# A change to a kernel

A Trainium2 kernel in raw Bass. Each change is traced through the code before it is run; then its result is given, and at the end why.

## The inputs

From the reference program:

~~~python
D_MODEL = 1024
BATCH = 1
SEQ = 256
DEPTH = 1
DA_HEADS = 8
DA_HEAD_DIM = 64
DA_V_DIM = 2 * DA_HEAD_DIM
DA_QK_W = DA_HEADS * 2 * DA_HEAD_DIM
DA_V_W = DA_HEADS * DA_V_DIM
Q_BLOCK = 128
DIL_PAIRS = ((128, 1), (512, 4), (2048, 16))
DIL_HEADS_PER_GROUP = 4
DIL_HEADS = DIL_HEADS_PER_GROUP * len(DIL_PAIRS)
DIL_HEAD_DIM = 64
DIL_W = DIL_HEADS * DIL_HEAD_DIM
DIL_OUT_W = DIL_HEADS_PER_GROUP * DIL_HEAD_DIM
N_BRANCH = 2
IN_COLS = 2 * DA_QK_W + DA_V_W + 3 * DIL_W + N_BRANCH * D_MODEL
ROPE_THETA = 500000.0
ROT_DIM = 16
D_FF = 2816
EPS = 1e-6
NEG = -1e30
N_META = 16
D_HY = 512
HY_GROUPS = 8
HY_SHORT = 3
HY_EMB = 33
HY_BANDS = (HY_EMB - 1) // 2
HY_FFN = 64
HY_TARGET = 1e-2
HY_DECAY_HI = 0.3
HY_DECAY_LO = 1.5
D_RG = 1024
RG_HEADS = 8
RG_HEAD_DIM = D_RG // RG_HEADS
RG_CONV = 4
RG_C = 8.0
PEER_HEADS = 8
N_KEYS = 128
N_EXPERTS = N_KEYS * N_KEYS
D_KEY = 256
D_HALF = D_KEY // 2
PEER_TOPK = 16
PEER_CHUNK = 16
D_IN = 3 * D_HY + 2 * D_RG + 2 * D_MODEL
def setup_inputs(seed=0):
    out = dict(first_inputs(seed))
    for name, value in second_inputs(seed + 1).items():
        if name != "x":
            out[name + "_2"] = value
    return out
def setup_inputs(seed=0):
    import zlib
    import numpy as np
    out = dict(_drawn_inputs(seed))
    spreads = {}
    factors = {'g_final_2': 8.287,
     'g_mix_2': 2.815,
     'b_gate_2': 7.675,
     'hy_conv_b_2': 2.895,
     'hy_b1_2': 2.889,
     'hy_freq_2': 8.0,
     'rg_gate_b_2': 27.47,
     'g_ffn_2': 30.728,
     'rg_conv_b_2': 6.03}
    for name, (base, spread) in spreads.items():
        noise = np.random.default_rng([zlib.crc32(name.encode()), seed]).standard_normal(out[name].shape)
        drawn = base * np.exp(spread * noise) if base else spread * noise
        out[name] = __import__('jax').numpy.asarray(drawn.astype(out[name].dtype))
    for name, factor in factors.items():
        out[name] = (out[name] * factor).astype(out[name].dtype)
    return out
~~~

## The kernel

This version passes the check below. Parts that the changes do not touch are left out, as marked.

~~~python
import math
from contextlib import ExitStack
import numpy as np
import concourse.bass as bass
from concourse import mybir
F32 = mybir.dt.float32
F32R = mybir.dt.float32r
I32 = mybir.dt.int32
U32 = mybir.dt.uint32
ALU = mybir.AluOpType
ACT = mybir.ActivationFunctionType
AX = mybir.AxisListType
P = 128
D = 1024
KT = D // P
T = 256
NM = 16
L = T + NM
# ... lines 19 to 21 left out
DA_H = 8
DH = 64
DIL = ((1, 64), (4, 64), (16, 64))
DIL_H = 4
# ... lines 26 to 28 left out
LAMBDA_INIT = 0.8 - 0.6 * math.exp(0.0)
HY = 512
HYT = HY // P
HB = 16
FW = 64
RT = D // P
RG_C = 8.0
# ... lines 36 to 48 left out
START, N_CHUNKS = {}, 0
for _name, _n in STAGES:
    START[_name] = N_CHUNKS
# ... lines 52 to 60 left out
COL, N_COLS = {}, 0
for _name, _n in COLUMNS:
    COL[_name] = N_COLS
    N_COLS += _n
LT = [(0, P), (P, P), (2 * P, NM)]
# ... lines 66 to 73 left out
def build(nc, x_d, meta_d, pos_d, stream_d, cols_d, w1_d, w2_d, w3_d, zt_d, decay_d, dft_d, idft_d, mask_d, sq_d, out_d):
    with ExitStack() as ctx:
# ... lines 76 to 81 left out
        def sem(name):
            return ctx.enter_context(nc.semaphore(name))
# ... lines 84 to 87 left out
        cols = sb("cols", [P, N_COLS])
        square = sb("square", [P, 3, P])
        ident, swap, ones = square[:, 0, :], square[:, 1, :], square[:, 2, :]
        stat = sb("stat", [P, 2, L])
        var, std, rstd = stat[:, 0, :], stat[:, 0, :], stat[:, 1, :]
        small = sb("small", [P, 256])
        arena = sb("arena", [P, NK * T])
# ... lines 95 to 100 left out
        ps = ctx.enter_context(nc.psum_tensor("ps", [P, 8, 512], F32))
# ... lines 102 to 114 left out
        def col(name, n=0):
            at = COL[name] + n
# ... lines 117 to 120 left out
        kre, kim = s.take(3, HY), s.take(3, HY)
        dft = s.take(3, 2, L)
        idft = s.take(3, 2, T)
# ... lines 124 to 136 left out
        zt, w1, w2, w3 = s.take(L), s.take(FW), s.take(FW), s.take(2 * HY)
        arg, turn, hdn = s.take(L), s.take(L), s.take(L)
        decay = s.take(3, 2, HY)
        kfb, ksum, kdif = s.take(2, HY), s.take(3, HY), s.take(3, HY)
        s = Space(arena)
        rope_c, rope_s = s.take(T), s.take(T)
        posi = s.take(T)
# ... lines 144 to 149 left out
        sg = s.take(16, T)
# ... lines 151 to 172 left out
        vt = sq[:, :, :].rearrange("p a b -> p (a b)")[:, 0:3 * HY].rearrange("p (a b) -> p a b", a=3)
# ... lines 174 to 188 left out
        landed = [sem(f"landed{i}") for i in range(NS)]
        chunk_done = sem("chunk_done")
        expert_landed = [sem(f"expert_landed{i}") for i in range(NX)]
        hi_ready = sem("hi_ready")
# ... lines 193 to 198 stand in the diff
        dve_step = sem("dve_step")
        act_step = sem("act_step")
        sq_ready, ssq_ready, var_ready, std_ready = sem("sq_ready"), sem("ssq_ready"), sem("var_ready"), sem("std_ready")
        h_ready, x_ready = sem("h_ready"), sem("x_ready")
        flt_pe, flt_arg, flt_sin, flt_k = sem("flt_pe"), sem("flt_arg"), sem("flt_sin"), sem("flt_k")
        lam_prod, lam_sum, lam_exp = sem("lam_prod"), sem("lam_sum"), sem("lam_exp")
        rope_arg, rope_sin = sem("rope_arg"), sem("rope_sin")
        silu_ready, act_ready = sem("silu_ready"), sem("act_ready")
        act_gated, act_hi = sem("act_gated"), sem("act_hi")
        raw_copied, swapped, qk_ready = sem("raw_copied"), sem("swapped"), sem("qk_ready")
        v_copied, gate_copied = sem("v_copied"), sem("gate_copied")
        da_scores, da_nbias, da_exp, da_mixed = sem("da_scores"), sem("da_nbias"), sem("da_exp"), sem("da_mixed")
        da_turned, da_tcopied, da_out, ot_ready = sem("da_turned"), sem("da_tcopied"), sem("da_out"), sem("ot_ready")
        dl_scores, dl_nbias, dl_exp, dl_prob = sem("dl_scores"), sem("dl_nbias"), sem("dl_exp"), sem("dl_prob")
        dl_turned, dl_tcopied, dl_out, od_ready = sem("dl_turned"), sem("dl_tcopied"), sem("dl_out"), sem("od_ready")
        sub_sq, sub_sum, sub_var, sub_std, oa_ready = sem("sub_sq"), sem("sub_sum"), sem("sub_var"), sem("sub_std"), sem("oa_ready")
        sg_ready, merged_ready = sem("sg_ready"), sem("merged_ready")
        in2_copied, hy_conv, rg_conv, vx_ready = sem("in2_copied"), sem("hy_conv"), sem("rg_conv"), sem("vx_ready")
        vt_turned, vt_ready, spec_ready, ys_ready = sem("vt_turned"), sem("vt_ready"), sem("spec_ready"), sem("ys_ready")
        conv_out, hy_ready = sem("conv_out"), sem("hy_ready")
        rg_gated, rg_tanh, rg_den, rg_sqrt, rg_ready, decay_ready = (
            sem("rg_gated"), sem("rg_tanh"), sem("rg_den"), sem("rg_sqrt"), sem("rg_ready"), sem("decay_ready"))
        merged2_ready = sem("merged2_ready")
        lam_e, sp_ready = sem("lam_e"), sem("sp_ready")
        pq_copied, sc_out, sc_copied = sem("pq_copied"), sem("sc_out"), sem("sc_copied")
        cv_ready, ce_ready, ew_ready, ew_turned, ewt_ready = (
            sem("cv_ready"), sem("ce_ready"), sem("ew_ready"), sem("ew_turned"), sem("ewt_ready"))
# ... lines 226 to 232 stand in the diff
            return buf[:, k, NM:L]
        def ffn_up(base, j):
            return base + (1 if j == 0 else 3 * j)
# ... lines 236 to 244 left out
        def tmp_spec(fn, n):
            return rgx[0:fn, :, :].rearrange("p a b -> p (a b)")[:, n * HY:(n + 1) * HY]
# ... lines 247 to 250 left out
        def gl_tile(pe, tile, m):
            pe.wait_ge(in2_copied, 5 * RT + RT + m - 1)
            tile(START["gl"] + m, ps[:, 4 + m % 2, 0:T], lambda k: real(h, k)).then_inc(chunk_done, 1)
        block = ctx.enter_context(nc.Block())
        @block.sync
        def _(sp):
            sp.dma_start(x[:, :, NM:L], x_d).then_inc(loaded_x, 16)
# ... lines 258 to 293 left out
            sp.dma_start(out_d, h[:, :, NM:L]).then_inc(stored, 16)
            sp.wait_ge(stored, 16)
        @block.gpsimd
        def _(pool):
            def lo(r, done, made, slot, split):
# ... lines 299 to 301 left out
                nc.gpsimd.tensor_tensor(split[r % NW][1], ring[:, slot, :], split[r % NW][0].bitcast(F32), ALU.subtract).then_inc(lo_up, 1)
# ... lines 303 to 309 left out
            nc.gpsimd.memset(hdn[64:65, :], 1.0).then_inc(iota_ready, 1)
            pool.wait_ge(iota_ready, 1)
# ... lines 312 to 315 left out
            nc.gpsimd.iota(iota, pattern=[[1, NK]], base=0, channel_multiplier=0, allow_small_or_imprecise_dtypes=True).then_inc(iota_ready, 1)
            pool.wait_ge(iota_ready, 2)
            nc.gpsimd.iota(io16, pattern=[[1, TOPK]], base=0, channel_multiplier=0, allow_small_or_imprecise_dtypes=True).then_inc(iota_ready, 1)
            pool.wait_ge(iota_ready, 3)
# ... lines 320 to 326 left out
            def down(e, i=0, step=0):
# ... lines 328 to 331 left out
                nc.gpsimd.tensor_tensor(peer_w[r % NW][1], ring[:, r % NX, :], peer_w[r % NW][0].bitcast(F32), ALU.subtract).then_inc(lo_down, 1)
# ... lines 333 to 346 left out
        def _(act_e):
            steps = [0]
            def link(ins):
                steps[0] += 1
# ... lines 351 to 367 stand in the diff
                for k in range(KT):
                    A(sq[:, k, 0:w], src(k), ACT.Square).then_inc(sq_ready, 1)
            def root(n, w):
                act_e.wait_ge(var_ready, n + 1)
                A(std[:, 0:w], var[:, 0:w], ACT.Sqrt).then_inc(std_ready, 1)
            def ffn_hi(f, base, r, i=None):
# ... lines 374 to 378 left out
                A(ffn_w[r % NW][0], ring[:, c % NS, :], ACT.Copy).then_inc(hi_ready, 1)
            def input_hi(n, ready, dst):
                for k in range(KT):
                    act_e.wait_ge(h_ready, ready + k + 1)
                    A(dst[:, k, 0:T], real(h, k), ACT.Copy).then_inc(h_hi, 1)
            act_e.wait_ge(loaded_x, 16)
            squares(0, lambda k: real(x, k), T)
            root(0, T)
# ... lines 387 to 402 stand in the diff
                    A(silu[:, buf, :], ps[:, 4 + buf, 0:T], ACT.Silu).then_inc(silu_ready, 1)
                ffn_hi(f, base, 3)
                if f:
# ... lines 406 to 420 left out
            act_e.wait_ge(chunk_done, START["qk"])
            squares(1, acc, T)
            root(1, T)
# ... lines 424 to 434 stand in the diff
            def da_exps(hd):
                act_e.wait_ge(da_nbias, hd + 1)
                if hd >= 2:
                    act_e.wait_ge(da_mixed, 2 * (hd - 1))
                for c in range(2):
                    for q in range(2):
                        A(da_p[:, hd % 2, 2 * c + q, :], ps[:, 2 * (hd % 2) + c, q * T:(q + 1) * T], ACT.Exp,
                          bias=small[:, 64 + 8 * (hd % 2) + 2 * c + q:65 + 8 * (hd % 2) + 2 * c + q], scale=DH ** -0.5,
# ... lines 443 to 472 stand in the diff
            act_e.wait_ge(sub_sum, 1)
            act_e.wait_ge(merged_ready, KT)
            for r in range(NW):
# ... lines 476 to 480 left out
            squares(4, lambda k: real(x, k), T)
# ... lines 482 to 488 left out
            act_e.wait_ge(loaded_const, 16 * N_CONST)
            squares(6, lambda k: x[:, k, :], L)
            root(6, L)
            for n in range(RT):
                act_e.wait_ge(chunk_done, START["rgx"] + n + 1)
                A(rgx[:, n, :], ps[:, 4 + n % 2, 0:L], ACT.Copy).then_inc(in2_copied, 1)
            for d in range(2):
                w = L if d == 0 else T
                for g, buf in ((0, r_g), (1, i_g)):
                    for t in range(RT):
                        n = (2 * d + g) * RT + t
                        act_e.wait_ge(rg_gated, n + 1)
                        A(buf[d][:, t, :], ps[:, 4 + n % 2, 0:w], ACT.Sigmoid, bias=col("rg_gate_b_2", n)).then_inc(in2_copied, 1)
            for n in range(3):
                act_e.wait_ge(vt_turned, n + 1)
                A(vt[0:LT[n][1], n, :], ps[0:LT[n][1], n, :], ACT.Copy).then_inc(vt_ready, 1)
            act_e.wait_ge(sp_ready, 2)
            act_e.wait_ge(in2_copied, RT + 4 * RT)
            for d in range(2):
                for t in range(RT):
                    A(m_g[d][:, t, :], r_g[d][:, t, :], ACT.Tanh, scale=small[:, 160 + 8 * d + t:161 + 8 * d + t]).then_inc(rg_tanh, 1)
            act_e.wait_ge(rg_tanh, 2 * RT)
            for d in range(2):
                for t in range(RT):
                    A(r_g[d][:, t, :], r_g[d][:, t, :], ACT.Exp, scale=small[:, 176 + 8 * d + t:177 + 8 * d + t]).then_inc(decay_ready, 1)
            for n in range(RT):
                act_e.wait_ge(chunk_done, START["rgg"] + n + 1)
                A(gg[:, n, :], ps[:, 4 + n % 2, 0:T], ACT.Gelu_apprx_tanh).then_inc(in2_copied, 1)
            for d in range(2):
                act_e.wait_ge(rg_den, d + 1)
                A(m_g[d][:, :, :], m_g[d][:, :, :], ACT.Sqrt).then_inc(rg_sqrt, 1)
            for n in range(16):
                act_e.wait_ge(chunk_done, START["gl"] + n + 1)
                A(sgl[:, n, :], ps[:, 4 + n % 2, 0:T], ACT.Sigmoid, bias=col("b_gate_2", n)).then_inc(in2_copied, 1)
# ... lines 523 to 527 left out
            for n in range(16):
                act_e.wait_ge(chunk_done, START["wq"] + n + 1)
                A(pq[:, n, :], ps[:, 4 + n % 2, 0:T], ACT.Copy).then_inc(pq_copied, 1)
            for b in range(8):
                act_e.wait_ge(sc_out, b + 1)
                A(sc[:, b // 4, 4 * (b % 4):4 * (b % 4) + 4, :].rearrange("p a b -> p (a b)"), ps[:, b, :], ACT.Copy).then_inc(sc_copied, 1)
            base = START["experts"]
            def expert_hi(r, i=0, step=0):
# ... lines 536 to 539 left out
                A(peer_w[r % NW][0], ring[:, r % NX, :], ACT.Copy).then_inc(hi_ready, 1)
# ... lines 541 to 561 left out
            def gates_out(q, i=0, step=0):
                act_e.wait_ge(g_token, i * step + (q + 1) if step else q + 1)
                t = bass.ds(i * (4 * step) + 4 * q, 4) if step else slice(4 * q, 4 * q + 4)
                A(gates_all[:, NA:NK, t], ps[:, 4 + q % 4, :].rearrange("p (t e) -> p e t", t=4)[:, NA:NK, :], ACT.Copy).then_inc(g_copied, 1)
# ... lines 566 to 579 left out
            def expert(done, buf):
                act_e.wait_ge(chunk_done, done)
                A(ge_p[:, buf, :], ps[:, 4 + buf, 0:T], ACT.Gelu_apprx_tanh).then_inc(gelu_ready, 1)
# ... lines 583 to 596 left out
        def _(dve):
            steps = [0]
            V = nc.vector
            def link(ins):
                steps[0] += 1
                ins.then_inc(dve_step, 1)
                dve.wait_ge(dve_step, steps[0])
            def mean_square(n, w, width=D, half=False):
                dve.wait_ge(ssq_ready, n + 1)
                f = 4.0 if half else 1.0
                V.tensor_scalar(var[:, 0:w], ps[:, 6, 0:w], f / width, f * EPS, ALU.mult, ALU.add).then_inc(var_ready, 1)
                dve.wait_ge(std_ready, n + 1)
                link(V.reciprocal(rstd[:, 0:w], std[:, 0:w]))
            def norm_in(n, name, src, dst, w):
                mean_square(n, w)
                for k in range(KT):
                    V.scalar_tensor_tensor(dst(k), src(k), col(name, k), rstd[:, 0:w], ALU.mult, ALU.mult).then_inc(h_ready, 1)
            def norm_out(n, name, half):
                mean_square(n, T, half=half)
                for k in range(KT):
                    link(V.scalar_tensor_tensor(h[:, k, 0:T], acc(k), col(name, k), rstd[:, 0:T], ALU.mult, ALU.mult))
                    V.tensor_tensor(real(x, k), real(x, k), h[:, k, 0:T], ALU.add).then_inc(x_ready, 1)
            def reduce_angle(a, q):
                link(V.tensor_scalar(q, a, 1.0 / TWO_PI, ROUND, ALU.mult, ALU.add))
                link(V.tensor_scalar(q, q, -ROUND, None, ALU.add))
                link(V.scalar_tensor_tensor(a, q, -PI1, a, ALU.mult, ALU.add))
                link(V.scalar_tensor_tensor(a, q, -PI2, a, ALU.mult, ALU.add))
                link(V.scalar_tensor_tensor(a, q, -PI3, a, ALU.mult, ALU.add))
                return V.tensor_scalar(a, a, PI_IN, -PI_IN, ALU.min, ALU.max)
            def split_gated(buf, src, split, n):
                dve.wait_ge(act_gated, n)
                V.tensor_copy(split[0][:, buf, :], src[:, buf, :]).then_inc(act_hi, 1)
                dve.wait_ge(act_hi, n)
                return V.tensor_tensor(split[1][:, buf, :], src[:, buf, :], split[0][:, buf, :].bitcast(F32), ALU.subtract)
            def input_lo(n, split):
                for k in range(KT):
                    dve.wait_ge(h_hi, n * KT + k + 1)
                    V.tensor_tensor(split[1][:, k, :], real(h, k), split[0][:, k, :].bitcast(F32), ALU.subtract).then_inc(h_lo, 1)
# ... lines 635 to 641 stand in the diff
            link(V.tensor_copy(ang, posi.bitcast(I32)))
            link(V.tensor_scalar(ang, ang, col("rope_inv"), None, ALU.mult))
            link(reduce_angle(ang, angq))
# ... lines 645 to 687 stand in the diff
                    dve.wait_ge(silu_ready, n)
                    V.tensor_tensor(act[:, buf, :], silu[:, buf, :], ps[:, 4 + buf, T:2 * T], ALU.mult).then_inc(act_gated, 1)
                    split_gated(buf, act, ffn_act, n).then_inc(act_ready, 1)
                one(f * FT + 1, 0)
# ... lines 692 to 697 left out
                        dve.wait_ge(chunk_done, i * 6 + (base + 3 * m - 1))
                        one(i * 2 + (f * FT + m + 1), m % 2)
                r = 3 * FT - 1
                down_lo(r, hi + r, (base + r) % NS, ffn_w)
# ... lines 702 to 707 stand in the diff
                link(V.tensor_tensor(rot[:, 0, :], ps[:, 6 + n % 2, 0:T], rope_s, ALU.mult))
# ... lines 709 to 714 stand in the diff
                V.tensor_copy(vd[:, b // 2, c0:c0 + cn], ps[:, 4 + b, 0:cn]).then_inc(v_copied, 1)
            def da_max(hd):
                dve.wait_ge(da_scores, hd + 1)
                o = 8 * (hd % 2)
                link(V.tensor_reduce(small[:, 48 + o:52 + o], ps[:, 2 * (hd % 2):2 * (hd % 2) + 2, :].rearrange("p c (q k) -> p c q k", q=2), AX.X, ALU.max, negate=True))
                V.tensor_scalar(small[:, 64 + o:68 + o], small[:, 48 + o:52 + o], DH ** -0.5, None, ALU.mult).then_inc(da_nbias, 1)
            def da_mix(hd):
                dve.wait_ge(da_exp, 4 * (hd + 1))
                o = 80 + 8 * (hd % 2)
                link(V.reciprocal(small[:, o:o + 4], small[:, o:o + 4]))
                link(V.tensor_scalar(small[:, o + 2:o + 4], small[:, o + 2:o + 4], small[:, 7:8], None, ALU.mult))
                if hd >= 2:
                    dve.wait_ge(da_turned, hd - 1)
                for q in range(2):
                    link(V.tensor_scalar(da_t[:, q, :], da_p[:, hd % 2, 2 + q, :], small[:, o + 2 + q:o + 3 + q], None, ALU.mult))
                    V.scalar_tensor_tensor(da_a[:, hd % 2, q, :], da_p[:, hd % 2, q, :], small[:, o + q:o + q + 1], da_t[:, q, :], ALU.mult, ALU.add).then_inc(da_mixed, 1)
# ... lines 731 to 734 left out
            for hd in range(DA_H):
# ... lines 736 to 741 left out
            dve.wait_ge(da_mixed, 2 * DA_H)
            dve.wait_ge(loaded_mask, 16)
            for j in range(DIL_H):
# ... lines 745 to 751 left out
                V.tensor_scalar(small[:, 100:102], small[:, 98:100], DH ** -0.5, None, ALU.mult).then_inc(dl_nbias, 1)
                dve.wait_ge(dl_exp, 2 * (j + 1))
                link(V.reciprocal(small[:, 106:108], small[:, 104:106]))
                for q in range(2):
                    V.tensor_scalar(dl_p[:, :, q, :], dl_p[:, :, q, :], small[:, 106 + q:107 + q], None, ALU.mult).then_inc(dl_prob, 1)
# ... lines 757 to 761 left out
            V.tensor_scalar(srstd[:, :, :], ps[:, 0:4, :].rearrange("p b (n t) -> p (b n) t", t=T), f / P, f * EPS, ALU.mult, ALU.add).then_inc(sub_var, 1)
# ... lines 763 to 768 left out
            for n in range(KT):
# ... lines 770 to 772 left out
                V.tensor_tensor(merged[:, n, :], rot[:, 0, :], rot[:, 1, :], ALU.add).then_inc(merged_ready, 1)
# ... lines 774 to 780 left out
            for n in range(RT):
                dve.wait_ge(in2_copied, n + 1)
                for d in range(2):
                    w = [col("rg_conv_w_2", (4 * d + j) * RT + n) for j in range(4)]
                    dst = xc[d][:, n, :]
                    src = rgx[:, n, :] if d == 0 else rgx[:, n, NM:L]
# ... lines 787 to 795 left out
            for n in range(12):
                dve.wait_ge(chunk_done, START["hyena"] + n + 1)
                src = ps[:, 4 + n % 2, :]
# ... lines 799 to 814 left out
            for d in range(2):
                dve.wait_ge(rg_sqrt, d + 1)
                f0 = 0 if d == 0 else T - 1
# ... lines 818 to 925 left out
            def first_key(e, buf, i=0):
# ... lines 927 to 933 left out
                V.tensor_tensor(peer_part[1][:, buf, :], tile, peer_part[0][:, buf, :].bitcast(F32), ALU.subtract).then_inc(peer_act, 1)
            def last_first_key(e):
# ... lines 936 to 938 left out
                V.tensor_tensor(peer_part[1][:, e % 2, :], gates_all[:, e, :], peer_part[0][:, e % 2, :].bitcast(F32), ALU.subtract).then_inc(peer_act, 1)
# ... lines 940 to 946 left out
            def expert(tile, n, buf):
# ... lines 948 to 952 left out
                V.tensor_tensor(peer_part[1][:, buf, :], act_p[:, buf, :], peer_part[0][:, buf, :].bitcast(F32), ALU.subtract).then_inc(peer_act, 1)
# ... lines 954 to 968 left out
            for n in range(KT):
                V.tensor_tensor(real(x, n), real(x, n), acc(n), ALU.add).then_inc(x_ready, 1)
            dve.wait_ge(x_ready, 40)
            norm_in(8, NORMS[8], lambda k: real(x, k), lambda k: real(h, k), T)
        @block.tensor
        def _(pe):
            M = nc.tensor.matmul
            def land(c):
                pe.wait_ge(landed[c % NS], 16 * (c // NS + 1))
            def tile(c, out, rhs, nk=KT, slot_cols=0):
                land(c)
                for k in range(nk):
                    ins = M(out, ring[:, c % NS, slot_cols + k * P:slot_cols + (k + 1) * P], rhs(k), start=(k == 0), stop=(k == nk - 1))
                return ins
            def product(out, w, cols_at, act_hl, start, stop):
                hi, lo = w[0][:, cols_at:cols_at + P], w[1][:, cols_at:cols_at + P]
                M(out, hi, act_hl[0], start=start, stop=False, skip_group_check=True)
                M(out, hi, act_hl[1], start=False, stop=False, skip_group_check=True)
                return M(out, lo, act_hl[0], start=False, stop=stop, skip_group_check=True)
            def sums(n, w):
                if n:
                    pe.wait_ge(var_ready, n)
                for k in range(KT):
# ... lines 992 to 1021 stand in the diff
                    for half in range(2):
                        n = f * 2 * FT + 2 * j + half + 1
                        pe.wait_ge(lo_up, n if i is None else i * 4 + n)
# ... lines 1025 to 1052 left out
            def swap_tile(n):
                pe.wait_ge(raw_copied, n + 1)
                if n >= 2:
                    pe.wait_ge(qk_ready, n - 1)
# ... lines 1057 to 1069 stand in the diff
                for k in range(KT):
                    c = START[name] + k
                    land(c)
                    for t in range(2):
                        for n in range(2):
                            w = min(512, width - 512 * n)
                            ins = M(ps[:, b0 + 2 * t + n, 0:w], h[:, k, NM + t * P:NM + (t + 1) * P], ring[:, c % NS, n * 512:n * 512 + w], start=(k == 0), stop=(k == KT - 1))
                    ins.then_inc(chunk_done, 1)
            pe.wait_ge(v_copied, 8)
            def da_score(hd):
                if hd >= 2:
                    pe.wait_ge(da_exp, 4 * (hd - 1))
                for c in range(2):
                    r0 = DH * c
                    for q in range(2):
                        ins = M(ps[:, 2 * (hd % 2) + c, q * T:(q + 1) * T], qk[r0:r0 + DH, hd, q * P:(q + 1) * P], qk[r0:r0 + DH, 8 + hd, :], start=True, stop=True)
# ... lines 1086 to 1098 stand in the diff
                for kt in range(2):
# ... lines 1100 to 1113 stand in the diff
                if j:
                    pe.wait_ge(dl_nbias, j)
                for g in range(3):
                    n = (DIL_H * g + j) // 2
# ... lines 1118 to 1123 stand in the diff
                for g in range(3):
                    for kt in range(2):
# ... lines 1126 to 1131 stand in the diff
                for n in range(6):
                    g, kt = n // 2, n % 2
                    at = (DIL_H * g + j) * DH
                    ins = M(ps[r0:r0 + DH, 7, 0:T], vd[:, kt, at:at + DH], dl_pt[:, g, kt, :], start=(n == 0), stop=(n == 5))
                ins.then_inc(dl_out, 1)
            for hd in range(DA_H):
                pe.wait_ge(sub_sq, hd + 1)
                ins = M(acc(hd), ones, sq[:, hd, 0:T], start=True, stop=True)
# ... lines 1140 to 1147 left out
            pe.wait_ge(oa_ready, DA_H)
# ... lines 1149 to 1172 left out
            for d in range(2):
                w = L if d == 0 else T
                for g in range(2):
                    c = START["rggate"] + 2 * d + g
                    land(c)
                    for t in range(RT):
# ... lines 1179 to 1181 left out
                        M(ps[:, 4 + n % 2, 0:w], ring[:, c % NS, t * P:(t + 1) * P], xc[d][:, t, :], start=True, stop=True).then_inc(rg_gated, 1)
# ... lines 1183 to 1190 left out
            for n in range(RT):
                if n >= 2:
                    pe.wait_ge(in2_copied, 5 * RT + n - 1)
                tile(START["rgg"] + n, ps[:, 4 + n % 2, 0:T], lambda k: real(h, k)).then_inc(chunk_done, 1)
# ... lines 1195 to 1316 left out
def _stream(i):
# ... lines 1318 to 1328 left out
    w2 = i["w_in_2"][0]
# ... lines 1330 to 1372 left out
def _constants():
# ... lines 1374 to 1379 left out
    decay = np.exp(-t * deltas).astype(f32)
# ... lines 1381 to 1384 left out
    dft = np.stack([np.cos(a), -np.sin(a)], 1).astype(f32)
    a = 2.0 * math.pi * np.outer(f, np.arange(NM, L)) / (2 * L)
    idft = (np.stack([np.cos(a), -np.sin(a)], 1) / L).astype(f32)
# ... lines 1388 to 1397 left out
    return {"zt": np.ascontiguousarray(z.T), "decay": _tiled(np.stack([decay, back], 1)), "dft": _tiled(dft), "idft": _tiled(idft),
            "mask": np.ascontiguousarray(np.stack(mask, 1)), "squares": np.ascontiguousarray(sq)}
# ... lines 1400 to 1421 left out
~~~

## The check

Each version is built for the chip and then run in the instruction-level simulator with its race detector on. The run must end, and the outputs must be finite and agree with the reference within bounds. A version can fail by a data race, a semaphore race, a deadlock, NaN or inf, wrong values, a read of memory that it has not written, or a refusal by the build. The simulator fills memory that was never written with NaN and refuses most reads of bytes that still belong to an earlier tile. The race detector takes semaphore waits and drains, with what follows from them, as order. Queue order serves between TensorE's matmuls and transposes, except in the row-tile case below; on another engine it does not order a compute instruction's write after an earlier compute instruction's read, whatever the distance. It also counts as data races, when nothing orders them, two engines on one PSUM bank and 32-partition quadrant, reads included; two matmuls from different row tiles of one tiling mode into one bank and quadrant; and two Pool instructions in which different Q7 cores both read or both write the same 16 partitions, the cores being counted from each operand's start partition. A wait on an engine's compute instruction covers its earlier compute instructions. Most reads of SBUF or PSUM bytes last written under another tensor's name are refused, padding included.

## Change 1, to the kernel above

~~~diff
--- before.py
+++ after.py
@@ -193,6 +193,7 @@
         lo_up, lo_down = sem("lo_up"), sem("lo_down")
         h_hi, h_lo = sem("h_hi"), sem("h_lo")
         loaded_mask = sem("loaded_mask")
+        loaded_vec = sem("loaded_vec")
         loaded_const = sem("loaded_const")
         loaded_x = sem("loaded_x")
         iota_ready = sem("iota_ready")
@@ -226,7 +227,7 @@
         ab_raw, ab_ready, g_token, g_copied, g_gated = sem("ab_raw"), sem("ab_ready"), sem("g_token"), sem("g_copied"), sem("g_gated")
         gelu_ready, peer_act = sem("gelu_ready"), sem("peer_act")
         stored = sem("stored")
-        N_CONST = 11
+        N_CONST = 8
         def acc(n):
             return ps[:, n // 2, (n % 2) * T:(n % 2 + 1) * T]
         def real(buf, k):
@@ -351,17 +352,9 @@
                 ins.then_inc(act_step, 1)
                 act_e.wait_ge(act_step, steps[0])
             A = nc.scalar.activation
-            act_e.dma_start(cols[:], cols_d).then_inc(loaded_const, 16)
-            act_e.dma_start(square[:], sq_d).then_inc(loaded_const, 16)
-            act_e.dma_start(posi.bitcast(I32), pos_d).then_inc(loaded_const, 16)
-            act_e.dma_start(x[:, :, 0:NM], meta_d).then_inc(loaded_const, 16)
-            act_e.dma_start(zt[0:2 * HB + 1, :], zt_d).then_inc(loaded_const, 16)
-            act_e.dma_start(w1[0:2 * HB + 1, :], w1_d).then_inc(loaded_const, 16)
-            act_e.dma_start(w2[0:FW, :], w2_d).then_inc(loaded_const, 16)
-            act_e.dma_start(w3[0:FW + 1, :], w3_d).then_inc(loaded_const, 16)
-            act_e.dma_start(decay, decay_d).then_inc(loaded_const, 16)
-            act_e.dma_start(dft, dft_d).then_inc(loaded_const, 16)
-            act_e.dma_start(idft, idft_d).then_inc(loaded_const, 16)
+            act_e.dma_start(cols[:], cols_d).then_inc(loaded_vec, 16)
+            act_e.dma_start(square[:], sq_d).then_inc(loaded_vec, 16)
+            act_e.dma_start(posi.bitcast(I32), pos_d).then_inc(loaded_vec, 16)
             def squares(n, src, w):
                 if n:
                     act_e.wait_ge(ssq_ready, n)
@@ -387,16 +380,17 @@
             for r in range(NW):
                 ffn_hi(0, START["ffn1"], r)
             input_hi(0, 0, ffn_h[0])
+            act_e.dma_start(x[:, :, 0:NM], meta_d).then_inc(loaded_const, 16)
+            act_e.dma_start(zt[0:2 * HB + 1, :], zt_d).then_inc(loaded_const, 16)
+            act_e.dma_start(w1[0:2 * HB + 1, :], w1_d).then_inc(loaded_const, 16)
+            act_e.dma_start(w2[0:FW, :], w2_d).then_inc(loaded_const, 16)
+            act_e.dma_start(w3[0:FW + 1, :], w3_d).then_inc(loaded_const, 16)
+            act_e.dma_start(decay, decay_d).then_inc(loaded_const, 16)
+            act_e.dma_start(dft, dft_d).then_inc(loaded_const, 16)
+            act_e.dma_start(idft, idft_d).then_inc(loaded_const, 16)
             act_e.wait_ge(rope_arg, 2)
             A(rope_s, ang, ACT.Sin).then_inc(rope_sin, 1)
             A(rope_c, angq, ACT.Sin).then_inc(rope_sin, 1)
-            for layer in range(2):
-                act_e.wait_ge(flt_arg, layer + 1)
-                A(hdn[0:FW, :], arg[0:FW, :], ACT.Sin).then_inc(flt_sin, 1)
-            act_e.wait_ge(lam_sum, 1)
-            A(small[:, 4:6], ps[:, 7, 0:2], ACT.Exp).then_inc(lam_exp, 1)
-            act_e.wait_ge(lam_e, 1)
-            A(small[:, 16:32], small[:, 32:48], ACT.Exp, scale=-1.0).then_inc(lam_exp, 1)
             def ffn(f, base):
                 def one(done, buf):
                     act_e.wait_ge(chunk_done, done)
@@ -424,11 +418,21 @@
             act_e.wait_ge(x_ready, 8)
             squares(2, lambda k: real(x, k), T)
             root(2, T)
+            def between(n):
+                if n == 0:
+                    act_e.wait_ge(lam_sum, 1)
+                    A(small[:, 4:6], ps[:, 0, 0:2], ACT.Exp).then_inc(lam_exp, 1)
+                    act_e.wait_ge(lam_e, 1)
+                    A(small[:, 16:32], small[:, 32:48], ACT.Exp, scale=-1.0).then_inc(lam_exp, 1)
+                if n in (3, 6):
+                    act_e.wait_ge(flt_arg, n // 3)
+                    A(hdn[0:FW, :], arg[0:FW, :], ACT.Sin).then_inc(flt_sin, 1)
             for n in range(28):
                 act_e.wait_ge(chunk_done, START["qk"] + n + 1)
                 if n >= 2:
                     act_e.wait_ge(qk_ready, n - 1)
                 A(raw[:, n % 2, :], ps[:, 4 + n % 2, 0:T], ACT.Copy).then_inc(raw_copied, 1)
+                between(n)
             act_e.wait_ge(chunk_done, START["vd"])
             for b in range(4):
                 A(va[:, b // 2, (b % 2) * 512:(b % 2 + 1) * 512], ps[:, b, :], ACT.Copy).then_inc(v_copied, 1)
@@ -443,30 +447,32 @@
                           accum_out=small[:, 80 + 8 * (hd % 2) + 2 * c + q:81 + 8 * (hd % 2) + 2 * c + q]).then_inc(da_exp, 1)
             def gate_copy(n):
                 act_e.wait_ge(chunk_done, START["gates"] + n + 1)
-                A(sg[:, n, :], ps[:, 4 + n % 2, 0:T], ACT.Copy).then_inc(gate_copied, 1)
+                A(sg[:, n, :], ps[:, 4 + n % 2 if n < DA_H else 6, 0:T], ACT.Copy).then_inc(gate_copied, 1)
             da_exps(0)
             for hd in range(DA_H):
                 if hd + 1 < DA_H:
                     da_exps(hd + 1)
-                gate_copy(2 * hd)
+                gate_copy(hd)
                 act_e.wait_ge(da_turned, hd + 1)
                 if hd >= 2:
                     act_e.wait_ge(da_out, hd - 1)
                 A(da_at[:, hd % 2, :], ps[:, 6, :], ACT.Copy).then_inc(da_tcopied, 1)
-                gate_copy(2 * hd + 1)
             for j in range(DIL_H):
                 act_e.wait_ge(dl_nbias, j + 1)
                 for q in range(2):
                     A(dl_p[:, :, q, :], dl_p[:, :, q, :], ACT.Exp, bias=small[:, 100 + q:101 + q], scale=DH ** -0.5,
                       accum_out=small[:, 104 + q:105 + q]).then_inc(dl_exp, 1)
+                gate_copy(DA_H + 2 * j)
                 act_e.wait_ge(dl_turned, j + 1)
                 if j >= 1:
                     act_e.wait_ge(dl_out, j)
                 A(dl_pt[:, :, :, :].rearrange("p a b c -> p a (b c)"), ps[:, 3:6, :], ACT.Copy).then_inc(dl_tcopied, 1)
+                gate_copy(DA_H + 2 * j + 1)
             act_e.wait_ge(ssq_ready, 3)
             for hd in range(DA_H):
                 act_e.wait_ge(ot_ready, hd + 1)
                 A(sq[:, hd, 0:T], ot[:, hd, :], ACT.Square).then_inc(sub_sq, 1)
+            act_e.wait_ge(gate_copied, 2 * KT)
             A(sg[:, :, :], sg[:, :, :], ACT.Sigmoid).then_inc(sg_ready, 1)
             act_e.wait_ge(sub_var, 1)
             A(srstd[:, :, :], srstd[:, :, :], ACT.Sqrt).then_inc(sub_std, 1)
@@ -635,7 +641,7 @@
             def down_lo(r, done, slot, split):
                 dve.wait_ge(hi_ready, done)
                 V.tensor_tensor(split[r % NW][1], ring[:, slot, :], split[r % NW][0].bitcast(F32), ALU.subtract).then_inc(lo_down, 1)
-            dve.wait_ge(loaded_const, 16 * N_CONST)
+            dve.wait_ge(loaded_vec, 16 * 3)
             dve.wait_ge(loaded_x, 16)
             norm_in(0, NORMS[0], lambda k: real(x, k), lambda k: real(h, k), T)
             input_lo(0, ffn_h)
@@ -645,43 +651,10 @@
             link(V.scalar_tensor_tensor(angq, ang, -1.0, ang, ALU.mult, ALU.min))
             link(V.tensor_scalar(angq, angq, math.pi / 2, None, ALU.add))
             V.tensor_scalar(ang, ang, col("rope_sign"), None, ALU.mult).then_inc(rope_arg, 2)
-            for layer, b in enumerate(("hy_b1_2", "hy_b2_2")):
-                dve.wait_ge(flt_pe, layer + 1)
-                at = COL["hy_freq_2"] + layer
-                link(V.tensor_scalar(arg[0:FW, :], ps[0:FW, 5, 0:L], cols[0:FW, COL[b]:COL[b] + 1], cols[0:FW, at:at + 1], ALU.add, ALU.mult))
-                reduce_angle(arg[0:FW, :], turn[0:FW, :]).then_inc(flt_arg, 1)
-            for n, (t0, tn) in enumerate(LT):
-                dve.wait_ge(flt_pe, 3 + n)
-                for d in range(2):
-                    link(V.tensor_tensor(kfb[0:tn, d, :], ps[0:tn, 4 + d, :], decay[0:tn, n, d, :], ALU.mult))
-                V.tensor_tensor(ksum[0:tn, n, :], kfb[0:tn, 0, :], kfb[0:tn, 1, :], ALU.add).then_inc(flt_k, 1)
-                V.tensor_tensor(kdif[0:tn, n, :], kfb[0:tn, 0, :], kfb[0:tn, 1, :], ALU.subtract).then_inc(flt_k, 1)
-                dve.wait_ge(flt_k, 2 * n + 2)
-            for n, (f0, fn) in enumerate(LT):
-                dve.wait_ge(flt_pe, 6 + n)
-                V.tensor_copy(kre[0:fn, n, :], ps[0:fn, 4, :]).then_inc(flt_k, 1)
-                V.tensor_copy(kim[0:fn, n, :], ps[0:fn, 5, :]).then_inc(flt_k, 1)
             for n in (1, 2):
                 V.tensor_tensor(small[:, n - 1:n], col(f"lambda_q{n}"), col(f"lambda_k{n}"), ALU.mult).then_inc(lam_prod, 1)
             lam = cols[:, COL["rg_lambda_2"]:COL["rg_lambda_2"] + 16]
             V.scalar_tensor_tensor(small[:, 32:48], lam, -1.0, lam, ALU.mult, ALU.max).then_inc(lam_e, 1)
-            dve.wait_ge(lam_exp, 2)
-            link(V.tensor_tensor(small[:, 6:7], small[:, 5:6], small[:, 4:5], ALU.subtract))
-            link(V.tensor_scalar(small[:, 7:8], small[:, 6:7], -LAMBDA_INIT, None, ALU.add))
-            e, w, w2s, pl = small[:, 16:32], small[:, 112:128], small[:, 128:144], small[:, 144:160]
-            link(V.tensor_scalar(w, e, 2.0, None, ALU.add))
-            link(V.reciprocal(w, w))
-            link(V.tensor_tensor(w, w, e, ALU.mult))
-            link(V.tensor_tensor(w2s, w, w, ALU.mult))
-            link(V.tensor_scalar(pl, w2s, 1.0 / 17, 1.0 / 15, ALU.mult, ALU.add))
-            for odd in (13, 11, 9, 7, 5, 3, 1):
-                link(V.tensor_tensor(pl, pl, w2s, ALU.mult))
-                link(V.tensor_scalar(pl, pl, 1.0 / odd, None, ALU.add))
-            link(V.tensor_tensor(pl, pl, w, ALU.mult))
-            link(V.tensor_scalar(w, lam, -1.0, 0.0, ALU.mult, ALU.max))
-            link(V.scalar_tensor_tensor(pl, pl, 2.0, w, ALU.mult, ALU.add))
-            V.tensor_scalar(small[:, 160:176], pl, RG_C, None, ALU.mult).then_inc(sp_ready, 1)
-            V.tensor_scalar(small[:, 176:192], pl, -RG_C, None, ALU.mult).then_inc(sp_ready, 1)
             def ffn(f, base):
                 hi = f * 3 * FT + 1
                 def one(n, buf):
@@ -702,6 +675,48 @@
             ffn(0, START["ffn1"])
             norm_out(1, NORMS[1], True)
             norm_in(2, NORMS[2], lambda k: real(x, k), lambda k: real(h, k), T)
+            def between(n):
+                if n in (1, 4):
+                    layer = n // 3
+                    if n == 1:
+                        dve.wait_ge(loaded_const, 16 * N_CONST)
+                    dve.wait_ge(flt_pe, layer + 1)
+                    b, at = COL[("hy_b1_2", "hy_b2_2")[layer]], COL["hy_freq_2"] + layer
+                    link(V.tensor_scalar(arg[0:FW, :], ps[0:FW, 1, 0:L], cols[0:FW, b:b + 1], cols[0:FW, at:at + 1], ALU.add, ALU.mult))
+                    reduce_angle(arg[0:FW, :], turn[0:FW, :]).then_inc(flt_arg, 1)
+                if n in (7, 10, 13):
+                    m = (n - 7) // 3
+                    tn = LT[m][1]
+                    dve.wait_ge(flt_pe, 3 + m)
+                    for d in range(2):
+                        link(V.tensor_tensor(kfb[0:tn, d, :], ps[0:tn, 1 + d, :], decay[0:tn, m, d, :], ALU.mult))
+                    V.tensor_tensor(ksum[0:tn, m, :], kfb[0:tn, 0, :], kfb[0:tn, 1, :], ALU.add).then_inc(flt_k, 1)
+                    V.tensor_tensor(kdif[0:tn, m, :], kfb[0:tn, 0, :], kfb[0:tn, 1, :], ALU.subtract).then_inc(flt_k, 1)
+                    dve.wait_ge(flt_k, 2 * m + 2)
+                if n in (16, 19, 22):
+                    m = (n - 16) // 3
+                    fn = LT[m][1]
+                    dve.wait_ge(flt_pe, 6 + m)
+                    V.tensor_copy(kre[0:fn, m, :], ps[0:fn, 1, :]).then_inc(flt_k, 1)
+                    V.tensor_copy(kim[0:fn, m, :], ps[0:fn, 2, :]).then_inc(flt_k, 1)
+                if n == 25:
+                    dve.wait_ge(lam_exp, 2)
+                    link(V.tensor_tensor(small[:, 6:7], small[:, 5:6], small[:, 4:5], ALU.subtract))
+                    link(V.tensor_scalar(small[:, 7:8], small[:, 6:7], -LAMBDA_INIT, None, ALU.add))
+                    e, w, w2s, pl = small[:, 16:32], small[:, 112:128], small[:, 128:144], small[:, 144:160]
+                    link(V.tensor_scalar(w, e, 2.0, None, ALU.add))
+                    link(V.reciprocal(w, w))
+                    link(V.tensor_tensor(w, w, e, ALU.mult))
+                    link(V.tensor_tensor(w2s, w, w, ALU.mult))
+                    link(V.tensor_scalar(pl, w2s, 1.0 / 17, 1.0 / 15, ALU.mult, ALU.add))
+                    for odd in (13, 11, 9, 7, 5, 3, 1):
+                        link(V.tensor_tensor(pl, pl, w2s, ALU.mult))
+                        link(V.tensor_scalar(pl, pl, 1.0 / odd, None, ALU.add))
+                    link(V.tensor_tensor(pl, pl, w, ALU.mult))
+                    link(V.tensor_scalar(w, lam, -1.0, 0.0, ALU.mult, ALU.max))
+                    link(V.scalar_tensor_tensor(pl, pl, 2.0, w, ALU.mult, ALU.add))
+                    V.tensor_scalar(small[:, 160:176], pl, RG_C, None, ALU.mult).then_inc(sp_ready, 1)
+                    V.tensor_scalar(small[:, 176:192], pl, -RG_C, None, ALU.mult).then_inc(sp_ready, 1)
             dve.wait_ge(rope_sin, 2)
             for n in range(28):
                 dve.wait_ge(swapped, n + 1)
@@ -709,6 +724,7 @@
                 link(V.tensor_tensor(rot[:, 1, :], raw[:, n % 2, :], rope_c, ALU.mult))
                 V.tensor_tensor(qk[:, n, :], rot[:, 0, :], rot[:, 1, :], ALU.add).then_inc(qk_ready, 1)
                 dve.wait_ge(qk_ready, n + 1)
+                between(n)
             dve.wait_ge(chunk_done, START["gates"])
             for b in range(4):
                 c0, cn = (b % 2) * 512, (512, 256)[b % 2]
@@ -992,30 +1008,8 @@
                     pe.wait_ge(sq_ready, KT * n + k + 1)
                     ins = M(ps[:, 6, 0:w], ones, sq[:, k, 0:w], start=(k == 0), stop=(k == KT - 1))
                 ins.then_inc(ssq_ready, 1)
-            pe.wait_ge(loaded_const, 16 * N_CONST)
+            pe.wait_ge(loaded_vec, 16 * 3)
             sums(0, T)
-            pe.wait_ge(iota_ready, 1)
-            M(ps[0:FW, 5, 0:L], w1[0:2 * HB + 1, :], zt[0:2 * HB + 1, :], start=True, stop=True).then_inc(flt_pe, 1)
-            pe.wait_ge(flt_sin, 1)
-            M(ps[0:FW, 5, 0:L], w2[0:FW, :], hdn[0:FW, :], start=True, stop=True).then_inc(flt_pe, 1)
-            pe.wait_ge(flt_sin, 2)
-            for n, (t0, tn) in enumerate(LT):
-                if n:
-                    pe.wait_ge(flt_k, 2 * n)
-                for d in range(2):
-                    ins = M(ps[0:tn, 4 + d, :], hdn[0:FW + 1, t0:t0 + tn], w3[0:FW + 1, d * HY:(d + 1) * HY], start=True, stop=True)
-                ins.then_inc(flt_pe, 1)
-            pe.wait_ge(flt_k, 6)
-            for n, (f0, fn) in enumerate(LT):
-                if n:
-                    pe.wait_ge(flt_k, 6 + 2 * n)
-                for d, src in ((0, ksum), (1, kdif)):
-                    for m, (t0, tn) in enumerate(LT):
-                        ins = M(ps[0:fn, 4 + d, :], dft[0:tn, m, d, f0:f0 + fn], src[0:tn, m, :], start=(m == 0), stop=(m == 2))
-                ins.then_inc(flt_pe, 1)
-            pe.wait_ge(flt_k, 12)
-            pe.wait_ge(lam_prod, 2)
-            M(ps[:, 7, 0:2], ones, small[:, 0:2], start=True, stop=True).then_inc(lam_sum, 1)
             def ffn(f, base):
                 def first(j, buf, i=None):
                     r = ffn_up(0, j) - 1
@@ -1057,13 +1051,44 @@
                 if n == 0:
                     pe.wait_ge(var_ready, 3)
                 M(ps[:, 6 + n % 2, 0:T], swap, raw[:, n % 2, :], start=True, stop=True).then_inc(swapped, 1)
+            def between(n):
+                if n == 2:
+                    pe.wait_ge(loaded_const, 16 * N_CONST)
+                    pe.wait_ge(iota_ready, 1)
+                    M(ps[0:FW, 1, 0:L], w1[0:2 * HB + 1, :], zt[0:2 * HB + 1, :], start=True, stop=True).then_inc(flt_pe, 1)
+                if n == 5:
+                    pe.wait_ge(flt_sin, 1)
+                    M(ps[0:FW, 1, 0:L], w2[0:FW, :], hdn[0:FW, :], start=True, stop=True).then_inc(flt_pe, 1)
+                if n in (8, 11, 14):
+                    m = (n - 8) // 3
+                    t0, tn = LT[m]
+                    if m:
+                        pe.wait_ge(flt_k, 2 * m)
+                    else:
+                        pe.wait_ge(flt_sin, 2)
+                    for d in range(2):
+                        ins = M(ps[0:tn, 1 + d, :], hdn[0:FW + 1, t0:t0 + tn], w3[0:FW + 1, d * HY:(d + 1) * HY], start=True, stop=True)
+                    ins.then_inc(flt_pe, 1)
+                if n in (17, 20, 23):
+                    m = (n - 17) // 3
+                    f0, fn = LT[m]
+                    pe.wait_ge(flt_k, 6 + 2 * m)
+                    for d, src in ((0, ksum), (1, kdif)):
+                        for k, (t0, tn) in enumerate(LT):
+                            ins = M(ps[0:fn, 1 + d, :], dft[0:tn, k, d, f0:f0 + fn], src[0:tn, k, :], start=(k == 0), stop=(k == 2))
+                    ins.then_inc(flt_pe, 1)
+            pe.wait_ge(lam_prod, 2)
+            M(ps[:, 0, 0:2], ones, small[:, 0:2], start=True, stop=True).then_inc(lam_sum, 1)
             for n in range(28):
                 if n >= 2:
                     pe.wait_ge(raw_copied, n - 1)
                 tile(START["qk"] + n, ps[:, 4 + n % 2, 0:T], lambda k: real(h, k)).then_inc(chunk_done, 1)
                 if n:
                     swap_tile(n - 1)
+                between(n)
             swap_tile(27)
+            pe.wait_ge(flt_k, 12)
+            pe.wait_ge(lam_exp, 1)
             for name, width, b0 in (("va", D, 0), ("vd", 3 * DIL_H * DH, 4)):
                 if b0:
                     pe.wait_ge(qk_ready, 28)
@@ -1086,13 +1111,13 @@
                 ins.then_inc(da_scores, 1)
             def gate_tile(n):
                 if n >= 2:
-                    pe.wait_ge(gate_copied, n - 1)
-                tile(START["gates"] + n, ps[:, 4 + n % 2, 0:T], lambda k: real(h, k)).then_inc(chunk_done, 1)
+                    pe.wait_ge(gate_copied, n - 1 if n < DA_H else n)
+                tile(START["gates"] + n, ps[:, 4 + n % 2 if n < DA_H else 6, 0:T], lambda k: real(h, k)).then_inc(chunk_done, 1)
             da_score(0)
             for hd in range(DA_H):
                 if hd + 1 < DA_H:
                     da_score(hd + 1)
-                gate_tile(2 * hd)
+                gate_tile(hd)
                 pe.wait_ge(da_mixed, 2 * (hd + 1))
                 if hd:
                     pe.wait_ge(da_tcopied, hd)
@@ -1100,14 +1125,13 @@
                     for q in range(2):
                         ins = nc.tensor.transpose(ps[:, 6, kt * T + q * P:kt * T + (q + 1) * P], da_a[:, hd % 2, q, kt * P:(kt + 1) * P], ident)
                 ins.then_inc(da_turned, 1)
-                gate_tile(2 * hd + 1)
                 pe.wait_ge(da_tcopied, hd + 1)
                 if hd:
                     pe.wait_ge(ot_ready, hd)
                 for kt in range(2):
                     ins = M(ps[:, 7, 0:T], va[:, kt, hd * P:(hd + 1) * P], da_at[:, hd % 2, kt * T:(kt + 1) * T], start=(kt == 0), stop=(kt == 1))
                 ins.then_inc(da_out, 1)
-            pe.wait_ge(gate_copied, 16)
+            pe.wait_ge(gate_copied, DA_H)
             pe.wait_ge(ot_ready, DA_H)
             for j in range(DIL_H):
                 r0 = DH * (j % 2)
@@ -1118,6 +1142,7 @@
                     for q in range(2):
                         ins = M(ps[:, g, q * T:(q + 1) * T], qk[r0:r0 + DH, 16 + n, q * P:(q + 1) * P], qk[r0:r0 + DH, 22 + n, :], start=True, stop=True)
                 ins.then_inc(dl_scores, 1)
+                gate_tile(DA_H + 2 * j)
                 pe.wait_ge(dl_prob, 2 * (j + 1))
                 if j:
                     pe.wait_ge(dl_tcopied, j)
@@ -1126,6 +1151,7 @@
                         for q in range(2):
                             ins = nc.tensor.transpose(ps[:, 3 + g, kt * T + q * P:kt * T + (q + 1) * P], dl_p[:, g, q, kt * P:(kt + 1) * P], ident)
                 ins.then_inc(dl_turned, 1)
+                gate_tile(DA_H + 2 * j + 1)
                 pe.wait_ge(dl_tcopied, j + 1)
                 if j:
                     pe.wait_ge(od_ready, j)
~~~

### Trace

1. The diff, hunk by hunk.
 - A new semaphore `loaded_vec`; `N_CONST` goes from 11 to 8.
 - ACT start: `cols`, `square`, `posi` now count on `loaded_vec`. The other eight DMAs are issued after `input_hi(0, 0, ffn_h[0])`, on `loaded_const`.
 - ACT: the filter `Sin`s and the lambda `Exp`s leave the front for `between(n)` in the qk loop. The lambda sum is read from bank 0 instead of 7.
 - ACT gates: copies 0 to 7 sit one per head in banks 4/5; copies 8 to 15 sit two per dilated head in bank 6. A wait `gate_copied` 16 precedes the sigmoid.
 - DVE: the first wait is `loaded_vec` 48. Filter and lambda work moves to `between(n)`, with banks 1 and 2 instead of 4 and 5.
 - PE: the same move; bank 0 takes the lambda sum, and waits `flt_k` 12 and `lam_exp` 1 stand before `va`. `gate_tile` gets new banks and places.

2. Do the DMA counts still match? Three DMAs give 48, and DVE and PE wait `16 * 3`. The remaining eight (`x` meta, `zt`, `w1`, `w2`, `w3`, `decay`, `dft`, `idft`) give 128 = 16·8. Both waits ask for the full total, which the Trainium skill's page on DMA requires, because a partial value does not say which bytes landed. `cols`, `ones`, `swap` and `ident` are first used after 48. `zt`, `w1`, `w2`, `w3` and `dft` are read by PE after its wait for 128 in `between(2)`; `decay` and the meta columns by DVE after the 128 wait in `between(1)`. ACT's later `col(...)` biases follow waits on DVE work that itself followed 48. The counts close.

3. Can the late DMAs land on bytes in use? `zt` to `kdif` come from a Space whose base is in the left-out lines 117 to 136, while `s = Space(arena)` for `rope_c` comes afterwards. Whether those bytes are shared with FFN or attention buffers is not printed. Nothing printed shows an overlap; the point stays open and gives no fault.

4. Bank 0, lambda sum. `pe.wait_ge(lam_prod, 2)` then `M(ps[:, 0, 0:2], ...)`. Do ACT or DVE still read `acc(0)` in bank 0? DVE's `norm_out(1)` reads every `acc(k)` before the matching `x_ready`; ACT's `squares(2)` follows `x_ready` 8. PE's `sums(2, T)` must precede, since the qk tiles need `h` from `norm_in(2)`, and no call lies between the printed `swap_tile` and the loop. It waits for `sq_ready` 17 to 24. So all `acc` reads of the first FFN are finished. ACT's read of bank 0 ends with `lam_exp` 1, and `va`, which writes banks 0 to 3, waits for that.

5. Does the three-engine interleave deadlock? First trips.
 - n=0: ACT waits `lam_sum` 1 (PE issued it before the loop) and `lam_e` 1 (DVE before the FFN).
 - DVE `between(1)` waits `flt_pe` 1. PE gives that in `between(2)`, after `tile(2)` (`raw_copied` 1) and `swap_tile(1)` (`raw_copied` 2). ACT gives both without DVE past qk 0.
 - ACT `between(3)` waits `flt_arg` 1, from DVE `between(1)`. ACT's copy 3 wanted `qk_ready` 2, incremented before `between(1)`.
 - PE `between(5)` waits `flt_sin` 1; its `swap_tile(4)` wants `raw_copied` 5 and `qk_ready` 3, both reachable.
 - DVE `between(4)` waits `flt_pe` 2, and PE's iteration 5 needs only `qk_ready` 3. Closed.
 - ACT `between(6)` waits `flt_arg` 2; PE `between(8)` waits `flt_sin` 2; its `swap_tile(7)` wants `qk_ready` 6, from DVE trip 5 after `between(4)`. Closed.

6. Middle and last trips. DVE 7, 10, 13 wait `flt_pe` 3, 4, 5, given by PE 8, 11, 14. PE 11 waits `flt_k` 2 and 14 waits 4, from DVE 7 and 10. PE at n=8 needs `qk_ready` 6 while DVE stands in `between(7)` with 8: enough. PE 17, 20, 23 wait `flt_k` 6, 8, 10; DVE 16, 19, 22 wait `flt_pe` 6, 7, 8. DVE 22 makes `flt_k` 12, for which PE waits after `swap_tile(27)`. DVE 25 waits `lam_exp` 2, already met. No cycle.

7. Banks 1 and 2, and the scratch buffers. PE rewrites bank 1 at 5 after `flt_sin` 1, which follows `flt_arg` 1 and so DVE's read. At 8 `flt_sin` 2 covers layer 2. At 11 and 14 `flt_k` 2m comes after both products; at 17 `flt_k` 6; afterwards 6+2m. `va` waits for 12. The qk tiles keep to banks 4/5 and the swaps to 6/7. ACT rewrites `hdn` only after `flt_arg` 2, after `flt_pe` 2, so PE has read it. DVE rewrites `arg` after `flt_pe` 2, after `flt_sin` 1. `kfb` is guarded by `dve.wait_ge(flt_k, 2 * m + 2)`. Row `hdn[64:65]` is covered by `iota_ready` 1.

8. Removed waits. PE's old `flt_k` 12 before the FFN protected banks 4/5; those banks now have no earlier writer, so nothing is lost. DVE's lambda chain moves ahead of `da_mix`, which reads `small[:, 7:8]`; that write is linked. `sp_ready` still rises to 2 ahead of ACT's later wait.

9. Gates 0 to 7. `gate_tile(n)` waits `gate_copied` n−1 for bank 4+n%2, last used by n−2, so the count is exact. Each head gives one tile on PE and one copy on ACT, before `da_turned`: PE's order is tile(hd), transposes; ACT's is copy(hd), wait turned. After the loop PE waits `gate_copied` 8, so banks 4 and 5 are free for the dilated transposes in 3 to 5.

10. Gates 8 to 15, bank 6. Does `gate_tile(8)` meet ACT's `da_at` copy from bank 6? PE had waited `da_tcopied` 8 at hd=7. It waits `gate_copied` 8; tile 9 waits 9; tile 15 waits 15: exactly all earlier copies. For j=0 ACT copies 8 before waiting `dl_turned`, and PE's tile 9 comes after `dl_turned`, so it can pass. For j=1 tile 10 needs 10, made by ACT after `dl_tcopied` 1, which needs only `dl_turned` 1. For j=3 tile 15 is copied after `dl_tcopied` 4. Scores use banks 0 to 2, transposes 3 to 5 and outputs 7; bank 6 meets nobody else. Later sums in bank 6 wait on ACT squares issued after copy 15. Chunk order stays 0 to 15, so slots in `ring` are used in order.

11. Row tiles. `dft` matmuls mix contraction sizes 128, 128, 16 in one bank: the 16-row form is another tiling mode, all starting at row 0. The half-height scores at rows 0 or 64 go to banks 0 to 2, the interposed gate matmuls to bank 6. `sg` is squashed in place only after `gate_copied` 16.

12. Forecast: the version should pass. The riskiest new access is the bank-6 gate tile between dilated heads, closed by `pe.wait_ge(gate_copied, n - 1 if n < DA_H else n)`; the unseen placement of the filter buffers is the remaining doubt.

Verdict before the run: it passes the check (chance of passing: 80 in 100).

### Result

The version passed the check.

## Why change 1 passed

A near version failed with a data race:

~~~text
RaceCondition: Single-core race (core 0)
READ(arena) without proper synchronization with prior op WRITE(arena) which is Activation instruction #241, but this READ is only synchronized with Activation instructions through #239.
Prior Instruction I-1009 : ACT Activation wait:S[chunk_done]>=126 out=[dt.float32@arena_set+17920:[[32768, 128], [1, 256]]] in=[dt.float32@ps_set+3072:[[4096, 128], [1, 256]], 0, 1, 0] func=ActivationFunctionType.Copy  update:S[gate_copied]++1
Current Instruction I-1027 : ACT Activation out=[dt.float32@arena_set+14080:[[32768, 128], [1, 4096]]] in=[dt.float32@arena_set+14080:[[32768, 128], [1, 4096]], 0, 1, 0] func=ActivationFunctionType.Sigmoid  update:S[sg_ready]++1
~~~

From that version to this one:

~~~diff
--- before.py
+++ after.py
@@ -473,4 +473,5 @@
                 act_e.wait_ge(ot_ready, hd + 1)
                 A(sq[:, hd, 0:T], ot[:, hd, :], ACT.Square).then_inc(sub_sq, 1)
+            act_e.wait_ge(gate_copied, 2 * KT)
             A(sg[:, :, :], sg[:, :, :], ACT.Sigmoid).then_inc(sg_ready, 1)
             act_e.wait_ge(sub_var, 1)
~~~

The easiest place to break was the in-place `A(sg[:, :, :], sg[:, :, :], ACT.Sigmoid)`. It reads 16·256 = 4096 elements written by the gate copies, on the same engine. The rule comes from the check: between compute instructions off TensorE, only semaphore waits and drains, with what follows from them, give order, and the message applies it to two ACT instructions.

Before the change all sixteen copies stood in the head loop. PE's `pe.wait_ge(gate_copied, 16)` came before the dilated scores, so ACT's later waits on what PE raises after it (`dl_turned`, `dl_out`) carried the order. The change lowers that wait to `DA_H` and ends the dilated loop with `gate_copy(DA_H + 2 * j + 1)`.

The near version lacks `act_e.wait_ge(gate_copied, 2 * KT)`. Its message names the copy at arena offset 17920: 17920 − 14080 = 3840 = 15·256, so `sg[:, 15, :]`, read from ps offset 3072 = 6·512, bank 6. That is `gate_copy(15)`, #241. Order reached only #239. Counting back past the `dl_pt` copy, that is likely `gate_copy(14)`, which `gate_tile(15)` awaits with `gate_copied` 15. The added line waits for 2·8 = 16 and covers #241.

On a chip. No chip run of this version is shown, and a pass in the simulator leaves that open.

The trace in hindsight. The forecast was right. Step 11 decided it in one clause, "only after `gate_copied` 16". The trace did not ask what ordered copy 15 without that line, and step 12 named the bank-6 tile as riskiest instead. Step 11's "half-height scores at rows 0 or 64 go to banks 0 to 2" holds for the dilated scores only: `da_score`, with `r0 = DH * c`, writes `2 * (hd % 2) + c`, so it reaches bank 3. The interleave counts in steps 5 and 6 and the gate counts in steps 9 and 10 recount correctly. Step 3 rested on left-out buffer placement, and step 4 on the unseen `sums(2, T)` call. The pass settles both doubts for the simulator only.

To carry over. When copies into a buffer move later on an engine that then reads the whole buffer in place, recount which semaphore wait covers the last copy, since the old order may have come through another engine's wait that the change lowers.
